# A change to a kernel

A Trainium2 kernel in Tile. Each change is traced through the code before it is run; then its result is given, and at the end why.

## The inputs

From the reference program:

~~~python
D_MODEL = 1024
BATCH = 1
SEQ = 1024
DEPTH = 2
DEC_BATCH = 8
DEC_SEQ = 1
PAST_LEN = 1024
PAGE_SIZE = 128
N_EVEN = (DEPTH + 1) // 2
N_ODD = DEPTH // 2
EPS = 1e-6
CONV_K = 4
ATT_HEADS = 8
ATT_HD = 64
ATT_W = ATT_HEADS * ATT_HD
ROT_DIM = ATT_HD // 4
ROPE_THETA = 500000.0
DILATION_PATTERNS = ((128, 1), (512, 4), (2048, 16))
WIN_MAX = max(w for w, _ in DILATION_PATTERNS)
SSD_HEADDIM = 64
SSD_INNER = D_MODEL
SSD_HEADS = SSD_INNER // SSD_HEADDIM
SSD_GROUPS = 2
SSD_STATE = 128
SSD_CHUNK = 128
SSD_CONV_CH = SSD_INNER + 2 * SSD_GROUPS * SSD_STATE
EVEN_SPLITS = (ATT_W, ATT_W, ATT_W, ATT_W, SSD_INNER, SSD_CONV_CH, SSD_HEADS)
EVEN_IN = sum(EVEN_SPLITS)
EVEN_MIX = ATT_W + SSD_INNER
MLSTM_INNER = 2 * D_MODEL
MLSTM_HEADS = 8
MLSTM_HD = MLSTM_INNER // MLSTM_HEADS
MLSTM_CHUNK = 128
ODD_SPLITS = (MLSTM_INNER, MLSTM_INNER, MLSTM_INNER, MLSTM_INNER, MLSTM_HEADS, MLSTM_HEADS, MLSTM_INNER)
ODD_IN = sum(ODD_SPLITS)
~~~

The reference program's inputs, by name, type and shape:

~~~text
x_prompt: float32 [1, 1024, 1024]
x_sample: float32 [8, 1, 1024]
cache_attn_k: float32 [1, 8, 1024, 8, 64]
cache_attn_v: float32 [1, 8, 1024, 8, 64]
state_ssd_conv: float32 [1, 8, 3, 1536]
state_ssd: float32 [1, 8, 16, 64, 128]
state_mlstm_conv: float32 [1, 8, 3, 4096]
state_mlstm_c: float32 [1, 8, 8, 256, 256]
state_mlstm_n: float32 [1, 8, 8, 256]
state_mlstm_m: float32 [1, 8, 8]
norm_w: float32 [2, 1024]
final_norm_w: float32 [1024]
w_in_even: float32 [1, 1024, 4624]
w_out_even: float32 [1, 1536, 1024]
ssd_conv_w: float32 [1, 4, 1536]
ssd_conv_b: float32 [1, 1536]
ssd_dt_bias: float32 [1, 16]
ssd_a_log: float32 [1, 16]
ssd_d: float32 [1, 16]
ssd_norm_w: float32 [1, 1024]
w_in_odd: float32 [1, 1024, 10256]
w_out_odd: float32 [1, 2048, 1024]
mlstm_conv_w: float32 [1, 4, 4096]
mlstm_conv_b: float32 [1, 4096]
mlstm_igate_b: float32 [1, 8]
mlstm_fgate_b: float32 [1, 8]
mlstm_norm_w: float32 [1, 2048]
~~~

## The kernel

This version passes the check below. Parts that the changes do not touch are left out, as marked.

~~~python
from collections import deque
from contextlib import ExitStack
import concourse.bass as bass
from concourse import mybir
F32 = mybir.dt.float32
F32R = mybir.dt.float32r
AF = mybir.ActivationFunctionType
ALU = mybir.AluOpType
AX = mybir.AxisListType
PSUM = bass.MemoryType.PSUM
DRAM = bass.MemoryType.DRAM
T = 1032
NP = 1024
NS = 8
CH = 344
W1 = 388
SLABS0 = 15
SLABS1 = 15
PS_MM = 3
EPS = 1e-6
PIECES = ((0, 256), (256, 256), (512, 520))
LOG1P = [1.0, 1.0 / 3, 1.0 / 5, 1.0 / 7, 1.0 / 9, 1.0 / 11, 1.0 / 13, 1.0 / 15]
def body(ctx, tc, I, O):
    nc = tc.nc
    V, A, G, PE = nc.vector, nc.scalar, nc.gpsimd, nc.tensor
    mult, add, sub, mx, mn = ALU.mult, ALU.add, ALU.subtract, ALU.max, ALU.min
    load = nc.sync.dma_start
    store = nc.sync.dma_start
    def pool(name, bufs=1, stack=ctx, **kw):
        return stack.enter_context(tc.tile_pool(name=name, bufs=bufs, **kw))
# ... lines 31 to 38 left out
    def scope(tag, slabs):
        st = ctx.enter_context(ExitStack())
        cur["stack"] = st
        cur["cst"] = pool("cst" + tag, 1, st)
        cur["sm"] = pool("sm" + tag, 2, st)
        cur["slab"] = pool("slab" + tag, slabs, st)
        return st
    def S(name, dt=F32):
        return cur["slab"].tile([128, 1040], dt, tag="S", name=name)
    def XS(name, dt=F32R):
        return xpool.tile([128, 1040], dt, tag="X", name=name)
    def EP(name, dt=F32):
        return cur["ep"].tile([128, 1040], dt, tag="E", name=name)
    def SM(name, shape, bufs=2, dt=F32):
        return cur["sm"].tile(shape, dt, tag=name, name=name, bufs=bufs)
    def MM(name="mm"):
        return ps.tile([128, 512], F32, tag="mm", name=name, bufs=PS_MM)
    def X(name="ax"):
        return ps.tile([128, 512], F32, tag="ax", name=name, bufs=8 - PS_MM)
    def TMP(name="tmp"):
        return tmpp.tile([128, 520], F32, tag="tmp", name=name)
    def D(name, shape):
        return dr.tile(shape, F32, name=name)
    def C(name, shape, src=None, p=None):
        t = (p or cur["cst"]).tile(shape, F32, name=name)
        if src is not None:
            load(t, src)
        return t
    def split(hi, lo, src, eng=V):
        A.copy(hi, src)
        eng.tensor_tensor(lo, src, hi.bitcast(F32), sub)
    def wsplit(src, n, th, tl, eng=V):
        raw = rawp.tile([128, 1040], F32, tag="raw", name="raw")
        load(raw[:, :n], src)
        split(th[:, :n], tl[:, :n], raw[:, :n], eng)
        return th, tl
    def mm3(out, terms):
        n = 3 * len(terms)
        i = 0
        for ah, al, bh, bl in terms:
            for l, r in ((ah, bh), (ah, bl), (al, bh)):
                PE.matmul(out, l, r, start=i == 0, stop=i == n - 1)
                i += 1
    class Weights:
        def __init__(self, srcs, engs=(V,)):
            self.engs = deque(engs)
            self.srcs = deque(srcs)
            self.ready = deque()
        def fetch(self):
            if self.srcs:
                src, n = self.srcs.popleft()
                p = cur["w"]
                th = p.tile([128, 1024], F32R, tag="wh", name="wh")
                tl = p.tile([128, 1024], F32R, tag="wl", name="wl")
                self.ready.append(wsplit(src, n, th, tl, self.engs[0]))
                self.engs.rotate(-1)
        def next(self, ahead=1):
            while len(self.ready) <= ahead and self.srcs:
                self.fetch()
            return self.ready.popleft()
    def proj_c(w, xh, xl, c):
        p = MM("pf")
        cs = slice(c * CH, (c + 1) * CH)
        terms = []
        for k in range(8):
            ws = slice(k * 128, (k + 1) * 128)
            terms.append((w[0][:, ws], w[1][:, ws], xh[k][:, cs], xl[k][:, cs]))
        mm3(p[:, :CH], terms)
        return p
    layer0 = scope("0", SLABS0)
    xs0 = [S(f"x{k}") for k in range(8)]
    for k in range(8):
        load(xs0[k][:, 0:256], I["xT"][:, k, 0:256])
    ident = C("ident", [128, 128], I["ident"], gcst)
    normw = C("normw", [128, 2, 8], I["normw"], gcst)
    ones = C("ones", [128, 128], None, gcst)
    G.memset(ones, 1.0)
# ... lines 116 to 120 left out
    def stat_r(acc, n, scale, post):
        p = X("pst")
        r = smg.tile([128, 8], F32, tag="str", name="str")
        cols = [(o, min(128, n - o)) for o in range(0, n, 128)]
        for j, (o, w) in enumerate(cols):
            PE.matmul(p[:w, j : j + 1], acc[:, o : o + w], ones[:, 0:1], start=True, stop=True)
        nb = n // 128
        for m, js in ((128, slice(0, nb)), (n % 128, slice(nb, nb + 1))):
            if m:
                rs = r[:m, js]
                V.tensor_scalar(rs, p[:m, js], scale, EPS, mult, add)
                G.tensor_tensor(rs, rs, mhalf[:m, js], ALU.pow)
                if post != 1.0:
                    V.tensor_scalar(rs, rs, post, None, mult)
        return r
    def r_bcast(r, n):
        out = []
        for c0 in range(0, n, 512):
            p = X("prb")
            for o in range(c0, min(n, c0 + 512), 128):
                w = min(128, n - o)
                dg = smg.tile([128, 128], F32, tag="dg", name="dg")
                V.tensor_scalar(dg[:w, :w], ident[:w, :w], r[:w, o // 128 : o // 128 + 1], None, mult)
                PE.matmul(p[:, o - c0 : o - c0 + w], ones[:w, :], dg[:w, :w], start=True, stop=True)
            out.append((c0, min(512, n - c0), p))
        return out
    def hsum(acc, src, first):
        if first:
            A.activation(acc, src, AF.Square)
        else:
            n = src.shape[-1]
            q = TMP("sq")
            A.activation(q[:, :n], src, AF.Square)
            V.tensor_tensor(acc, acc, q[:, :n], add)
    def scaled(t, src, wcol, pbs):
        for o, w, p in pbs:
            V.scalar_tensor_tensor(t[:, o : o + w], src[:, o : o + w], wcol, p[:, :w], mult, mult)
    def sink(src, wcol, pbs, hi, lo, eng=V, xs=None):
        n = src.shape[-1]
        t = TMP("xnt")
        scaled(t, src, wcol, pbs)
        split(hi, lo, t[:, :n], eng)
        if xs is not None:
            split(xs[:, 0:8], xs[:, 8:16], t[:, 512:520])
    def pairs(tiles):
        return lambda k, c0, w: tiles[k // 2][:, (k % 2) * 520 + c0 : (k % 2) * 520 + c0 + w]
    def gate_c(w, xh, xl, c, dst):
        p = proj_c(w, xh, xl, c)
        th = TMP("gth")
        A.activation(th[:, :CH], p[:, :CH], AF.Tanh, scale=0.5)
        V.scalar_tensor_tensor(dst, th[:, :CH], 1.0, p[:, :CH], add, mult)
    def conv_c(w, xh, xl, c, raw, samp):
        p = proj_c(w, xh, xl, c)
        if c < 2:
            A.copy(raw[:, 3 + c * CH : 3 + (c + 1) * CH], p[:, :CH])
        else:
            A.copy(raw[:, 3 + 2 * CH : 3 + NP], p[:, : CH - 8])
            V.tensor_copy(samp, p[:, CH - 8 : CH])
    def conv_tail(raw, o, w4, b1, tail):
        V.tensor_scalar(o[:, :NP], raw[:, 0:NP], w4[:, 0:1], b1, mult, add)
        for j in range(1, 4):
            V.scalar_tensor_tensor(o[:, :NP], raw[:, j : j + NP], w4[:, j : j + 1], o[:, :NP], mult, add)
        G.tensor_scalar(tail, raw[:, NP : NP + 3], 1.0, None, mult)
        A.activation(raw[:, :NP], o[:, :NP], AF.Tanh)
        V.scalar_tensor_tensor(o[:, :NP], raw[:, :NP], 1.0, o[:, :NP], add, mult)
    def conv_raw():
        raw = S("craw")
        G.memset(raw[:, 0:3], 0.0)
        return raw
    def conv_sample(raws, hist, w, b, n, outconv):
        y = SM("csy", [128, 12, 8], 1)[:, :n]
        t = SM("cst", [128, 12, 8], 1)[:, :n]
        def wb(j):
            return w[:, :, j : j + 1].broadcast_to([128, n, 8])
        V.tensor_tensor(y, hist[:, :, 0, :], wb(0), mult)
        for j in range(1, 4):
            src = hist[:, :, j, :] if j < 3 else raws
            V.tensor_tensor(t, src, wb(j), mult)
            V.tensor_tensor(y, y, t, add)
        V.tensor_tensor(y, y, b.unsqueeze(2).broadcast_to([128, n, 8]), add)
        A.activation(t, y, AF.Tanh)
        V.scalar_tensor_tensor(t, t, 1.0, y, add, mult)
# ... lines 203 to 205 left out
    def softplus_neg(x, n, neg):
# ... lines 207 to 210 left out
        A.activation(e, e, AF.Exp, scale=-1.0)
        V.tensor_scalar(a, e, 2.0, None, add)
        V.reciprocal(a, a)
        V.tensor_tensor(e, e, a, mult)
        V.tensor_tensor(u, e, e, mult)
        V.tensor_scalar(a, u, LOG1P[7], None, mult)
        for c in LOG1P[6:0:-1]:
            V.scalar_tensor_tensor(a, a, c, u, add, mult)
        V.scalar_tensor_tensor(a, a, LOG1P[0], e, add, mult)
        if neg:
            V.tensor_scalar(x, x, 0.0, None, mn)
            V.scalar_tensor_tensor(x, a, -2.0, x, mult, add)
        else:
            V.tensor_scalar(x, x, 0.0, None, mx)
            V.scalar_tensor_tensor(x, a, 2.0, x, mult, add)
    xh = [XS(f"xh{k}") for k in range(8)]
    xl = [XS(f"xl{k}") for k in range(8)]
    w1stack = ctx.enter_context(ExitStack())
    w1p = pool("w1p", 5, w1stack)
    def w1_fetch(g, j):
        th = w1p.tile([128, 2 * W1], F32R, tag="w1h", name="w1h")
        tl = w1p.tile([128, 2 * W1], F32R, tag="w1l", name="w1l")
        return wsplit(I["w1"][g, j], 2 * W1, th, tl)
    w1q = deque((g, j) for g in range(4) for j in range(4))
    w1r = deque(w1_fetch(*w1q.popleft()) for _ in range(2))
    for c0, n in PIECES[1:]:
        for k in range(8):
            load(xs0[k][:, c0 : c0 + n], I["xT"][:, k, c0 : c0 + n])
    for c0, n in PIECES:
        acc = TMP("acc")[:, :n]
        cs = slice(c0, c0 + n)
        for k in range(8):
            hsum(acc, xs0[k][:, cs], k == 0)
        pbs = r_bcast(stat_r(acc, n, 1.0 / 1024, 1.0), n)
        for k in range(8):
            sink(xs0[k][:, cs], normw[:, 0, k : k + 1], pbs, xh[k][:, cs], xl[k][:, cs])
        if c0 == 0:
            w1r.extend(w1_fetch(*w1q.popleft()) for _ in range(2))
    rot_c = C("rot_c", [128, 9, 16], I["rot_c"])
    rot_s = C("rot_s", [128, 9, 16], I["rot_s"])
    amask = S("amask")
    load(amask[:, :1024], I["amask"])
    dtr = C("dtr", [128, 9, 16])
    G.memset(dtr, 0.0)
    scw = C("scw", [128, 12, 4], I["scw"])
    scb = C("scb", [128, 12], I["scb"])
    G.tensor_scalar(scw, scw, 0.5, None, mult)
    G.tensor_scalar(scb, scb, 0.5, None, mult)
    dsk = C("dsk", [128, 8], I["dsk"])
    snw = C("snw", [128, 8], I["snw"])
    qd = D("qd", [8, 512])
    kd = D("kd", [8, 512])
    vd = D("vd", [8, 512])
    ad = D("ad", [4, 128, NP])
    zd = D("zd", [12, 128, T])
    aT = [None] * 4
    qT = [None] * 4
    kT = [None] * 4
    vt = [None] * 4
    side = deque()
    def pump(n=1):
        for _ in range(n):
            if side:
                side.popleft()()
    att_state = {}
    def att_a(g, i, h):
        n = 128 * (i + 1)
        hs = slice(h * 64, h * 64 + 64)
        P = S("P")
        st = SM("ast", [128, 4], 4)
# ... lines 281 to 292 left out
    def att_b(g, i, h):
        n = 128 * (i + 1)
        nb = -(-n // 512)
        hs = slice(h * 64, h * 64 + 64)
        P, st = att_state.pop((g, i, h))
        if h == 0:
            att_state["ao"] = SM("ao", [128, 128])
        ao = att_state["ao"]
        PT = S("PT")
# ... lines 302 to 324 left out
    def att_pump(n, limit):
        for _ in range(n):
            k = att_state.setdefault("pos", 0)
            if k > limit * 16 or k > len(att_seq):
                return
            if k < len(att_seq) and k < limit * 16:
                att_a(*att_seq[k])
            elif k < len(att_seq):
                return
            if k > 0:
                att_b(*att_seq[k - 1])
            att_state["pos"] = k + 1
    def qkv_block(g, b, wp):
        m = 128 if b < 8 else 8
        c0 = b * 128
        p = MM("pq")
        terms = []
        for k in range(8):
            wv = slice((k % 2) * W1, (k % 2) * W1 + W1)
            terms.append((xh[k][:, c0 : c0 + m], xl[k][:, c0 : c0 + m], wp[k // 2][0][:, wv], wp[k // 2][1][:, wv]))
        mm3(p[:m, :W1], terms)
        qk = SM("qk", [128, 4, 64], 3)
        A.copy(qk[:m].rearrange("p a b -> p (a b)"), p[:m, 0:256])
        V.tensor_copy(dtr[:m, b, 4 * g : 4 * g + 4], p[:m, 384:388])
        ra = SM("ra", [128, 4, 16])
        cb = rot_c[:m, b : b + 1, :].broadcast_to([m, 4, 16])
        s1 = rot_s[:m, b : b + 1, 0:8].broadcast_to([m, 4, 8])
        s2 = rot_s[:m, b : b + 1, 8:16].broadcast_to([m, 4, 8])
        G.tensor_tensor(ra[:m, :, 0:8], qk[:m, :, 8:16], s1, mult)
        G.tensor_tensor(ra[:m, :, 8:16], qk[:m, :, 0:8], s2, mult)
        G.tensor_tensor(qk[:m, :, 0:16], qk[:m, :, 0:16], cb, mult)
        G.tensor_tensor(qk[:m, :, 0:16], qk[:m, :, 0:16], ra[:m], add)
        if b < 8:
            V.tensor_copy(vt[g][:, c0 : c0 + 128], p[:, 256:384])
            store(O["ak"][c0 : c0 + 128, g * 128 : g * 128 + 128], qk[:, 2:4, :].rearrange("p a b -> p (a b)"))
            return qk
        gs = slice(g * 128, g * 128 + 128)
        vs = SM("vs", [8, 128])
        A.copy(vs, p[:8, 256:384])
        store(O["aks"][:, gs], qk[:8, 2:4, :].rearrange("p a b -> p (a b)"))
        store(O["avs"][:, gs], vs)
        store(qd[:, gs], qk[:8, 0:2, :].rearrange("p a b -> p (a b)"))
        store(kd[:, gs], qk[:8, 2:4, :].rearrange("p a b -> p (a b)"))
        store(vd[:, gs], vs)
    def qk_T(g, b, qk):
        c0 = b * 128
        pt = X("pqk")
        for j in range(2):
            PE.transpose(pt[:, j * 128 : j * 128 + 128], qk[:, 2 * j : 2 * j + 2, :].rearrange("p a b -> p (a b)"), ident)
        A.activation(qT[g][:, c0 : c0 + 128], pt[:, 0:128], AF.Copy, scale=-0.125)
        V.tensor_copy(kT[g][:, c0 : c0 + 128], pt[:, 128:256])
    for g in range(4):
        while len(w1r) < 4:
            w1r.append(w1_fetch(*w1q.popleft()))
        wp = [w1r.popleft() for _ in range(4)]
        qT[g], kT[g], vt[g] = S("qT"), S("kT"), S("vt")
        prev = None
        for b in range(9):
            qk = qkv_block(g, b, wp)
            if prev is not None:
                qk_T(g, b - 1, prev)
            prev = qk
            if b == 7 and w1q:
                w1r.append(w1_fetch(*w1q.popleft()))
            att_pump(2, g)
        store(
            O["av"].rearrange("(b p) f -> p b f", p=128)[:, :, g * 128 : g * 128 + 128],
            vt[g][:, :1024].rearrange("p (b f) -> p b f", b=8),
        )
    w1stack.close()
    wstack0 = ctx.enter_context(ExitStack())
    cur["w"] = pool("wp0", 2, wstack0)
    cur["ep"] = pool("ep0", 3, wstack0)
    wq0 = Weights([(I["wf"][f], 1024) for f in range(24)])
    dtb = C("dtb", [128, 16], I["dtb"].partition_broadcast(128))
    alog = C("alog", [128, 16], I["alog"].partition_broadcast(128))
    dtf = dtr.rearrange("p a b -> p (a b)")
    dta = C("dta", [128, 9, 16])
    dtaf = dta.rearrange("p a b -> p (a b)")
    acum = C("acum", [128, 128])
    nacum = C("nacum", [128, 128])
    wl = C("wl", [128, 128])
    dec = C("dec", [128, 128])
    acd = D("acd", [128, 128])
    def dt_prep():
        V.tensor_tensor(dtr, dtr, dtb.unsqueeze(1).broadcast_to([128, 9, 16]), add)
        softplus_neg(dtf, 144, False)
        A.activation(alog, alog, AF.Exp)
        V.tensor_scalar(alog, alog, -1.0, None, mult)
        V.tensor_tensor(dta, dtr, alog.unsqueeze(1).broadcast_to([128, 9, 16]), mult)
        pac = X("pac")
        PE.matmul(pac[:, 0:128], tri, dtaf[:, 0:128], start=True, stop=True)
# ... lines 417 to 424 left out
        act_sb = smg.tile([128, 128], F32, tag="dg", name="act_sb")
# ... lines 426 to 435 left out
    def dec_prep():
        for t, src in ((q_b, qd), (k_b, kd), (v_b, vd)):
            for hf in range(2):
                load(t[hf * 64 : hf * 64 + 64], src.rearrange("b (h d) -> (b h) d", d=64))
    def dec_k(j):
        t = S("dk")
        load(t[:, :1024], I["ck"][:, j * 1024 : j * 1024 + 1024])
        tv = t[:, :1024].rearrange("p (a b) -> p a b", b=64)
        G.tensor_tensor(tv, tv, q_b.unsqueeze(1).broadcast_to([128, 16, 64]), mult)
        V.reduce_sum(dsc[:, j * 16 : j * 16 + 16], tv, AX.X)
    def dec_soft():
        t = SM("dnk", [128, 64], 1)
        V.tensor_tensor(t, q_b, k_b, mult)
        V.reduce_sum(dsc[:, 128:129], t, AX.X)
        V.scalar_tensor_tensor(dsc, dsc, 0.125, decm, mult, add)
        V.reduce_max(dao[:, 65:66], dsc, AX.X)
        nm_ = SM("dnm", [128, 1], 1)
        V.tensor_scalar(nm_, dao[:, 65:66], -1.0, None, mult)
        A.activation(dsc, dsc, AF.Exp, bias=nm_, accum_out=dao[:, 64:65])
    def dec_v(j):
        t = S("dv")
        load(t[:, :1024], I["cv"][:, j * 1024 : j * 1024 + 1024])
        tv = t[:, :1024].rearrange("p (a b) -> p a b", b=128)
        G.tensor_tensor(tv, tv, dsc[:, 0:128].unsqueeze(1).broadcast_to([128, 8, 128]), mult)
        V.reduce_sum(dao[:, j * 8 : j * 8 + 8], tv, AX.X)
    def dec_fin():
# ... lines 462 to 473 left out
        store(attd.rearrange("b (h d) -> (b h) d", d=64), o2[:, 0:64])
        o3 = TMP("do3")[:8, :512]
        load(o3, attd)
        att_state["o3"] = o3
    def dec_fin2():
        o3 = att_state["o3"]
        p = X("pda")
        for g in range(4):
            PE.transpose(p[:, g * 8 : g * 8 + 8], o3[:, g * 128 : g * 128 + 128], ident[:8, :8])
        V.tensor_copy(asamp.rearrange("p a b -> p (a b)"), p[:, 0:32])
    dq = deque([dec_prep])
    dq.extend(lambda j=j: dec_k(j) for j in range(8))
    dq.append(dec_soft)
    dq.extend(lambda j=j: dec_v(j) for j in range(8))
    dq.append(dec_fin)
    def dpump(n):
        for _ in range(n):
            if dq:
                dq.popleft()()
    scs = C("scs", [128, 12, 3, 8], I["scs"])
    xbs = C("xbs", [128, 12, 8])
    cvo = C("cvo", [128, 12, 3])
    xbc = []
    for f in range(12):
# ... lines 498 to 500 left out
        for c in range(3):
            conv_c(w, xh, xl, c, raw, xbs[:, f])
            if f < 6:
                att_pump(1, 4)
            if f > 3:
                dpump(1)
        conv_tail(raw, o, scw[:, f], scb[:, f : f + 1], cvo[:, f])
        xbc.append(o)
        if f == 5:
            att_pump(20, 4)
        if f == 7:
            dt_prep()
    xy, bc = xbc[:8], xbc[8:]
    store(O["sconv"], cvo)
    st = C("ssdst", [128, 1040])
    ssd_state = {}
    def ssd_prep(c, g):
        tok = slice(c * 128, c * 128 + 128)
        g0 = c * 16 + g * 8
        E = EP("sE")[:, :1024]
        load(E, acd[g0 : g0 + 8, :].rearrange("h i -> (h i)").partition_broadcast(128))
        Ev = E.rearrange("p (h i) -> p h i", h=8)
        Bt, Ct = bc[g], bc[2 + g]
        Cev = None
        if c > 0:
            Ce = S("sC")
            Cev = Ce[:, :1024].rearrange("p (h i) -> p h i", h=8)
            A.activation(Ce[:, :1024], E, AF.Exp)
            V.tensor_tensor(Cev, Cev, Ct[:, tok].unsqueeze(1).broadcast_to([128, 8, 128]), mult)
        G.affine_select(Ev, Ev, [[0, 8], [1, 128]], ALU.is_ge, -1e30, base=0, channel_multiplier=-1)
        for h in range(8):
            A.activation(Ev[:, h], Ev[:, h], AF.Exp, bias=nacum[:, g0 + h : g0 + h + 1])
        pc = X("pcb")
        PE.matmul(pc[:, 0:128], Bt[:, tok], Ct[:, tok], start=True, stop=True)
        PE.transpose(pc[:, 128:256], Bt[:, tok], ident)
        V.tensor_tensor(Ev, Ev, pc[:, 0:128].unsqueeze(1).broadcast_to([128, 8, 128]), mult)
        bt = SM("sbt", [128, 128])
        A.copy(bt, pc[:, 128:256])
        px = X("pxt")
        for j in range(4):
            PE.transpose(px[:, j * 128 : j * 128 + 128], xy[4 * g + j][:, tok], ident)
        xx = S("sx")
        gi = slice(g0, g0 + 8)
        xd = xx[:, 0:512].rearrange("p (h d) -> p h d", h=8)
        xw = xx[:, 512:1024].rearrange("p (h d) -> p h d", h=8)
        pxv = px.rearrange("p (h d) -> p h d", h=8)
        V.tensor_tensor(xd, pxv, dtf[:, gi].unsqueeze(2).broadcast_to([128, 8, 64]), mult)
        V.tensor_tensor(xw, pxv, wl[:, gi].unsqueeze(2).broadcast_to([128, 8, 64]), mult)
        ssd_state[c, g] = (Ev, Cev, bt, xx, xd)
    def ssd_main(c, g):
        tok = slice(c * 128, c * 128 + 128)
        gi = slice(c * 16 + g * 8, c * 16 + g * 8 + 8)
        Ev, Cev, bt, xx, xd = ssd_state.pop((c, g))
        py = X("py")
        for j in range(4):
            for hh in range(2):
# ... lines 557 to 559 left out
                if c > 0:
                    PE.matmul(o, st[:, g * 512 + h * 64 : g * 512 + h * 64 + 64], Cev[:, h], start=False, stop=True)
        pl = X("psl")
        PE.matmul(pl, bt, xx[:, 512:1024], start=True, stop=True)
# ... lines 564 to 566 left out
        else:
            sv = sg.rearrange("p (h d) -> p h d", h=8)
            V.tensor_tensor(sv, sv, dec[:, gi].unsqueeze(2).broadcast_to([128, 8, 64]), mult)
            V.tensor_tensor(sg, sg, pl, add)
        for j in range(4):
            f = 4 * g + j
            V.scalar_tensor_tensor(xy[f][:, tok], xy[f][:, tok], dsk[:, f : f + 1], py[:, j * 128 : j * 128 + 128], mult, add)
    x_b = C("x_b", [128, 64])
    y_b = C("y_b", [128, 64])
# ... lines 576 to 581 left out
    def dss_prep():
# ... lines 583 to 590 left out
        t2 = smg.tile([128, 128], F32, tag="dg", name="dst2")[:64]
# ... lines 592 to 606 left out
    def dss_step(j):
        t = S("dst")
        load(t[:, :1024], I["sst"][:, j * 1024 : j * 1024 + 1024])
        xd = SM("dxd", [128, 8])
        V.tensor_scalar(xd, x_b[:, j * 8 : j * 8 + 8], dsc2[:, 0:1], None, mult)
        for u in range(2):
            o = TMP("dso")[:, :512]
            ov = o.rearrange("p (a b) -> p a b", b=128)
            tu = t[:, u * 512 : u * 512 + 512]
            tv = tu.rearrange("p (a b) -> p a b", b=128)
            G.tensor_tensor(ov, xd[:, 4 * u : 4 * u + 4].unsqueeze(2).broadcast_to([128, 4, 128]), B_b.unsqueeze(1).broadcast_to([128, 4, 128]), mult)
            V.scalar_tensor_tensor(tu, tu, dsc2[:, 1:2], o, mult, add)
            G.tensor_tensor(ov, tv, C_b.unsqueeze(1).broadcast_to([128, 4, 128]), mult)
            V.reduce_sum(y_b[:, j * 8 + 4 * u : j * 8 + 4 * u + 4], ov, AX.X)
        store(O["ssds"][:, j * 1024 : j * 1024 + 1024], t[:, :1024])
    def dss_fin():
        V.scalar_tensor_tensor(y_b, x_b, dsc2[:, 2:3], y_b, mult, add)
        store(syd.rearrange("b (h d) -> (b h) d", d=64), y_b)
        o3 = rawp.tile([128, 1040], F32, tag="raw", name="so3")[:8, :1024]
        load(o3, syd)
        att_state["o3"] = o3
    def dss_fin2():
        o3 = att_state["o3"]
        p = X("psy")
        for f in range(8):
            PE.transpose(p[:, f * 8 : f * 8 + 8], o3[:, f * 128 : f * 128 + 128], ident[:8, :8])
        for f in range(8):
            V.tensor_copy(xy[f][:, NP:T], p[:, f * 8 : f * 8 + 8])
    dq.append(dss_prep)
    dq.extend(lambda j=j: dss_step(j) for j in range(8))
    dq.insert(len(dq) - 5, dec_fin2)
    dq.extend([dss_fin, lambda: None, lambda: None, dss_fin2])
    h1d = D("h1d", [8, 128, T])
    yop = [([], []), ([], [])]
    aop = [([], []), ([], [])]
    bg = deque()
    def bpump(n):
        for _ in range(n):
            if bg:
                bg.popleft()()
    def mix_y(hv, alloc):
        n = 520 if hv else 512
        c0 = 512 * hv
        box = {}
        zs = deque()
        def zload(f):
            z = TMP("zl")
            load(z[:, :n], zd[f, :, c0 : c0 + n])
            zs.append(z)
        def gate(f):
            y = xy[f][:, c0 : c0 + n]
            if f == 0:
                zload(0)
            if f < 7:
                zload(f + 1)
            V.tensor_tensor(y, y, zs.popleft()[:, :n], mult)
            if f == 0:
                box["acc"] = SM("yac", [128, 520], 1)[:, :n]
            hsum(box["acc"], y, f == 0)
        def stat():
            box["r"] = stat_r(box["acc"], n, 0.25 / 1024, 0.5)
        def bcast():
            box["p"] = r_bcast(box["r"], n)
        def out(k):
            if k % 2 == 0:
                for u in range(2):
                    yop[hv][u].append(alloc(k // 2, u))
            hi, lo = (pairs(yop[hv][u])(k, 0, n) for u in range(2))
            sink(xy[k][:, c0 : c0 + n], snw[:, k : k + 1], box["p"], hi, lo)
        bg.extend(lambda f=f: gate(f) for f in range(8))
        bg.extend([stat, bcast])
        bg.extend(lambda k=k: out(k) for k in range(8))
    def mix_att(hv, src):
        n = 520 if hv else 512
        for p in range(2):
            for u in range(2):
                aop[hv][u].append(XS("ao"))
            r, hi, lo = (t.rearrange("p (j t) -> p j t", j=2)[:, :, :n] for t in (src(p), aop[hv][0][p], aop[hv][1][p]))
            split(hi, lo, r)
    def out_f(wq, nk, ops, hv, res, dst):
        n = 520 if hv else 512
        r = rawp.tile([128, 1040], F32, tag="raw", name="res")
# ... lines 689 to 692 left out
        for i in range(nk):
            w, o = wq(i)
            for c0, m, p in pieces:
                ah, al = (ops[hv][u](i, c0, m) for u in range(2))
                ws = slice(o, o + 128)
                for q, (wt, at) in enumerate(((w[0], ah), (w[0], al), (w[1], ah))):
                    PE.matmul(p[:, :m], wt[:, ws], at, start=i == 0 and q == 0, stop=i == nk - 1 and q == 2)
        for c0, m, p in pieces:
            V.tensor_tensor(dst[:, c0 : c0 + m], p[:, :m], r[:, c0 : c0 + m], add)
        return dst[:, :n]
    def wstream(wts):
        st_ = {"n": 0}
        def get(i):
            if st_["n"] % 8 == 0:
                st_["w"] = wts.next()
            o = (st_["n"] % 8) * 128
            st_["n"] += 1
            return st_["w"], o
        return get
    sq = deque((c, g) for c in range(8) for g in range(2))
    pend = deque()
    def ssd_pump(n=1):
        for _ in range(n):
            if sq:
                k = sq.popleft()
                ssd_prep(*k)
                pend.append(k)
            if len(pend) > 1 or (pend and not sq):
                ssd_main(*pend.popleft())
    wqo = Weights([(I["wo0"][j], 1024) for _ in range(2) for j in range(12)])
    gA = []
    ssd_pump(1)
    for f in range(12):
        w = wq0.next()
        if f == 8:
            ssd_pump(20)
            while pend:
                ssd_main(*pend.popleft())
            store(O["ssd"], st[:, :1024])
            mix_y(0, lambda k, u: S("mh", F32R) if u == 0 or k == 0 else EP("ml", F32R))
        if f == 11:
            wqo.fetch()
        for c in range(3):
            t = TMP("gz")
            c0 = c * CH
            if f >= 8:
                a = TMP("al")
                n = min(CH, NP - c0)
                load(a[:, :n], ad[f - 8, :, c0 : c0 + n])
                if c == 2:
                    G.tensor_scalar(a[:, n:CH], asamp[:, f - 8], 1.0, None, mult)
            gate_c(w, xh, xl, c, t[:, :CH])
            if f < 8:
                store(zd[f][:, c0 : c0 + CH], t[:, :CH])
                if c < 2 or f < 2:
                    ssd_pump(1)
                dpump(1)
                continue
            if f % 2 == 0 and c == 0:
                gA.append(S("gA"))
            if c < 2:
                o = (f % 2) * 520 + c0
                n = min(CH, 512 - c0)
                V.scalar_tensor_tensor(gA[-1][:, o : o + n], t[:, :n], 0.5, a[:, :n], mult, mult)
            if c > 0:
                n = max(512 - c0, 0)
                V.scalar_tensor_tensor(t[:, n:CH], t[:, n:CH], 0.5, a[:, n:CH], mult, mult)
                store(zd[f][:, c0 + n : c0 + CH], t[:, n:CH])
            bpump(2)
    bpump(40)
    mix_att(0, lambda p: gA[p])
    def operand(hv, u):
        def f(i, c0, w):
            if i < 8:
                return pairs(yop[hv][u])(i, c0, w)
            return pairs(aop[hv][u])(i - 8, c0, w)
        return f
    xsm = gcst.tile([128, 8, 16], F32R, name="xsm")
    hacc = st
    xh1, xl1 = [], []
    def xn1_piece(hv, src):
        n = 520 if hv else 512
        c0 = 512 * hv
        box = {}
        def stat():
            box["r"] = stat_r(hacc[:, hv * 520 : hv * 520 + n], n, 1.0 / 1024, 1.0)
        def bcast():
            box["p"] = r_bcast(box["r"], n)
        def out(k):
            if hv == 0:
                xh1.append(XS(f"yh{k}"))
                xl1.append(XS(f"yl{k}"))
            hi, lo = (t[k][:, c0 : c0 + n] for t in (xh1, xl1))
            sink(src(k)[:, :n], normw[:, 1, k : k + 1], box["p"], hi, lo, G if hv and k % 2 else V, xsm[:, k] if hv else None)
        bg.extend([stat, bcast])
        bg.extend(lambda k=k: out(k) for k in range(8))
    def h1_reload(k):
        t = rawp.tile([128, 1040], F32, tag="raw", name="h1r")
        load(t[:, :512], h1d[k][:, 0:512])
        return t
    def attB(p):
        r = rawp.tile([128, 1040], F32, tag="raw", name="atB")
        load(r.rearrange("p (j t) -> p j t", j=2), zd[8 + 2 * p : 10 + 2 * p, :, 512:T].rearrange("j p t -> p j t"))
        return r
    h1 = None
    ops = [[operand(hv, u) for u in range(2)] for hv in range(2)]
    wst = wstream(wqo)
    for hv in range(2):
        n = 520 if hv else 512
        c0 = 512 * hv
        if hv:
            h1 = [S("h1") for _ in range(4)]
        for f in range(8):
            dst = pairs(h1)(f, 0, n) if hv else None
            dst = out_f(wst, 12, ops, hv, I["xT"][:, f, c0 : c0 + n], dst)
            store(h1d[f][:, c0 : c0 + n], dst)
            hsum(hacc[:, hv * 520 : hv * 520 + n], dst, f == 0)
            if hv == 0:
                dpump(4)
                if f == 0:
                    dpump(40)
                    mix_y(1, lambda k, u: S("mh", F32R))
                if f < 7:
                    bpump(3)
                if f == 5:
                    mix_att(1, attB)
            elif f == 1:
                xn1_piece(0, h1_reload)
            if hv and f > 1:
                bpump(2)
    xn1_piece(1, lambda k: pairs(h1)(k, 0, 520))
    bpump(40)
    xh, xl = xh1, xl1
    wstack0.close()
    layer0.close()
    layer1 = scope("1", SLABS1)
    cur["w"] = pool("wp1", 2, layer1)
    wq1 = Weights([(I[n_][h, j], 1024) for h in range(8) for n_, cnt in (("wq", 4), ("wz", 2)) for j in range(cnt)])
    gb = C("gb", [128, 16], I["gb"].partition_broadcast(128))
    wgr = C("wgr", [128, 8, 16], I["wg"])
    wgs = cur["cst"].tile([128, 8, 32], F32R, name="wgs")
    split(wgs[:, :, 0:16], wgs[:, :, 16:32], wgr)
    mnw = C("mnw", [128, 16], I["mnw"])
    G.tensor_scalar(mnw, mnw, 0.5, None, mult)
    mcw = C("mcw", [128, 32, 4], I["mcw"])
    mcb = C("mcb", [128, 32], I["mcb"])
    G.tensor_scalar(mcw, mcw, 0.5, None, mult)
    G.tensor_scalar(mcb, mcb, 0.5, None, mult)
# ... lines 841 to 858 left out
    def gates_c(c):
        p = MM("pg")
        cs = slice(c * CH, (c + 1) * CH)
        for k in range(8):
            PE.matmul(p[:32, :CH], wgs[:, k], xh[k][:, cs], start=k == 0, stop=False)
            PE.matmul(p[:32, :CH], wgs[:, k], xl[k][:, cs], start=False, stop=k == 7)
        A.copy(g32[:32, cs], p[:32, :CH])
    def gates():
        pgt = X("pgt")
        for b in range(8):
            PE.transpose(pgt[:, b * 32 : b * 32 + 32], g32[:32, b * 128 : b * 128 + 128], ident[:32, :32])
        PE.transpose(pgt[:8, 256:288], g32[:32, NP:T], ident[:32, :32])
        for m, bs, cs in ((128, slice(0, 8), slice(0, 256)), (8, slice(8, 9), slice(256, 288))):
            pv = pgt[:m, cs].rearrange("p (b q) -> p b q", q=32)
            nb = bs.stop - bs.start
            for t, o in ((ig, 0), (lf, 8)):
                V.tensor_copy(t[:m, bs], pv[:, :, o : o + 8])
                V.tensor_tensor(t[:m, bs], t[:m, bs], pv[:, :, 16 + o : 24 + o], add)
                V.tensor_tensor(t[:m, bs], t[:m, bs], gb[:m, o : o + 8].unsqueeze(1).broadcast_to([m, nb, 8]), add)
        softplus_neg(lff, 72, True)
        for g in range(4):
# ... lines 880 to 937 left out
    def head_norm(x, d, m, half):
        V.reciprocal(d[:, 1:2], d[:, 0:1])
        if half != 1.0:
            V.tensor_scalar(d[:, 1:2], d[:, 1:2], half, None, mult)
        bs = SM("mbs", [128, 8], 3)[:m]
        V.bn_stats(bs[:, 0:6], x)
        V.bn_aggr(bs[:, 6:8], bs[:, 0:6])
        V.tensor_scalar(d[:, 2:3], bs[:, 7:8], d[:, 1:2], d[:, 1:2], mult, mult)
        G.tensor_scalar(d[:, 2:3], d[:, 2:3], EPS, None, add)
        G.tensor_tensor(d[:, 2:3], d[:, 2:3], mhalf[:m, 0:1], ALU.pow)
        G.tensor_tensor(d[:, 2:3], d[:, 2:3], d[:, 1:2], mult)
        V.tensor_scalar(x, x, bs[:, 6:7], d[:, 2:3], sub, mult)
    def ml_prep(hd, c):
        h = hd["h"]
        tok = slice(c * 128, c * 128 + 128)
        ix = c * 8 + h
        E = SM("mE", [128, 128], 3)
# ... lines 955 to 976 left out
        tok = slice(c * 128, c * 128 + 128)
# ... lines 978 to 1000 left out
    def ml_out(hd, c):
        h = hd["h"]
        tok = slice(c * 128, c * 128 + 128)
        x = hd["x", c]
        pH = X("mH")
        for j in range(2):
            PE.transpose(pH[:, j * 128 : j * 128 + 128], x[:, j * 128 : j * 128 + 128], ident)
        hT = SM("mhT", [128, 2, 128])
        for j in range(2):
            V.scalar_tensor_tensor(hT[:, j], pH[:, j * 128 : j * 128 + 128], mnw[:, 2 * h + j : 2 * h + j + 1], hd["z"][j][:, tok], mult, mult)
        store(hTd[2 * h : 2 * h + 2, :, tok].rearrange("j p t -> p j t"), hT)
    def dml_group(g):
# ... lines 1013 to 1049 left out
        def step(j):
# ... lines 1051 to 1053 left out
            for e in range(4):
                es = slice(e * 256, e * 256 + 256)
                dd = j * 4 + e
                V.scalar_tensor_tensor(t[:, es], vb[:, 0:256], kw[:, dd : dd + 1], t[:, es], mult, add)
# ... lines 1058 to 1062 left out
        def fin():
# ... lines 1064 to 1075 left out
            for h2 in range(2):
                for j in range(2):
                    t_ = 2 * (2 * g + h2) + j
                    pv = ph[:, j * 16 : j * 16 + 16].rearrange("p (b h) -> p h b", h=2)[:, h2]
                    V.scalar_tensor_tensor(hss[:, t_], pv, mnw[:, t_ : t_ + 1], szs[:, t_], mult, mult)
        side.extend(lambda j=j: step(j) for j in range(8))
        side.extend([lambda: None, lambda: None, fin])
    wvp = deque((h, j) for h in range(8) for j in range(4))
    wvr = deque()
    def wv_fetch(n):
        for _ in range(n):
            h, j = wvp.popleft()
            wvr.append(wsplit(I["wvo"][h, j], 1024, S("wvh", F32R), S("wvl", F32R), G))
    def vo_block(hd, c, wv):
        p = MM("pvo")
        g, h2 = divmod(hd["h"], 2)
        if c < 8:
            terms = []
            for k in range(8):
                o = (k % 2) * 512
                terms.append((xh[k][:, c * 128 : c * 128 + 128], xl[k][:, c * 128 : c * 128 + 128], wv[k // 2][0][:, o : o + 512], wv[k // 2][1][:, o : o + 512]))
            mm3(p, terms)
            vv = SM("mvv", [128, 257])
# ... lines 1099 to 1103 left out
        else:
            for k in range(8):
                o = (k % 2) * 512
                for u in range(2):
                    PE.matmul(p[:16], xsm[:, k], wv[k // 2][u][:, o : o + 512], start=k == 0 and u == 0, stop=k == 7 and u == 1)
            vo8 = TMP("vo8")[:, :512]
            A.copy(vo8[:16], p[:16])
            for u in range(2):
                for j in range(2):
                    store(svo[u, j, g, :, h2], vo8[u * 8 : u * 8 + 8, j * 256 : j * 256 + 256])
    def mstage(hd, c):
        if c < 8:
            ml_prep(hd, c)
        if 1 <= c <= 8:
            ml_main(hd, c - 1)
        if 2 <= c <= 9:
            ml_out(hd, c - 2)
    def head_end(hd):
        h = hd["h"]
        for j in range(2):
            store(O["mc"][h, j * 128 : j * 128 + 128], hd["C"][:, j, 0:256])
        V.tensor_scalar(nout[:, 2 * h : 2 * h + 2], hd["C"][:, :, 256], 0.5, None, mult)
    tail = deque()
    for h in range(8):
        g, h2 = divmod(h, 2)
        hd = {"h": h}
        qk = []
        for jj in range(2):
            raws = [conv_raw(), conv_raw()]
            if h == 0 and jj == 0:
                wts = [wq1.next(1), wq1.next(0)]
                for c in range(3):
                    for u in range(2):
                        conv_c(wts[u], xh, xl, c, raws[u], mxs[:, u])
                    gates_c(c)
                gates()
            for u in range(2):
                j = 2 * jj + u
                t_ = 4 * h + j
                if h or jj:
                    w = wq1.next()
                    for c in range(3):
                        conv_c(w, xh, xl, c, raws[u], mxs[:, j])
                    if tail:
                        tail.popleft()()
                o = S("cout")
                conv_tail(raws[u], o, mcw[:, t_], mcb[:, t_ : t_ + 1], mcv[:, t_])
                qk.append(o)
            pump(2)
        while tail:
            tail.popleft()()
        hd["q"], hd["k"] = qk[0:2], qk[2:4]
        wv_fetch(2)
# ... lines 1157 to 1160 left out
        for j in range(2):
            w = wq1.next()
            t2 = S("msz")
            for c in range(3):
                gate_c(w, xh, xl, c, t2[:, c * CH : (c + 1) * CH])
            V.tensor_copy(szs[:, 2 * h + j], t2[:, NP:T])
            hd["z"].append(t2)
            wv_fetch(1)
            pump()
        wv = [wvr.popleft() for _ in range(4)]
        hd["C"] = SM("Cst", [128, 2, 257])
        for c in range(9):
            vo_block(hd, c, wv)
            if c == 1:
                p = X("pms")
                PE.transpose(p[:32, 0:128], t.rearrange("p a b -> p (a b)"), ident)
                t2 = SM("mst2", [32, 128], 1)
                V.tensor_copy(t2, p[:32, 0:128])
                for j in range(4):
                    store(sqk[j // 2, g, :, h2, (j % 2) * 128 : (j % 2) * 128 + 128], t2[j * 8 : j * 8 + 8])
            mstage(hd, c)
            pump()
        tail.append(lambda hd=hd: mstage(hd, 9))
        tail.append(lambda hd=hd: head_end(hd))
        if h2 == 1:
            tail.append(lambda g=g: dml_group(g))
    wqf = Weights([(I["wo1"][f][:, o * 1024 : o * 1024 + 1024], 1024) for _ in range(2) for f in range(8) for o in range(2)], (G,))
    def hT_half(hv, mh, ml, ks):
        n = 520 if hv else 512
        for k in ks:
            al = S if hv and k < 3 else XS
            mh.append(al("oh", F32R))
            ml.append(al("ol", F32R))
            r = rawp.tile([128, 1040], F32, tag="raw", name="hld")
            rv, hi, lo = (t.rearrange("p (j t) -> p j t", j=2) for t in (r, mh[k], ml[k]))
            load(rv[:, :, :512], hTd[2 * k : 2 * k + 2, :, 512 * hv : 512 * hv + 512].rearrange("j p t -> p j t"))
            if hv:
                G.tensor_scalar(rv[:, :, 512:520], hss[:, 2 * k : 2 * k + 2], 1.0, None, mult)
            split(hi[:, :, :n], lo[:, :, :n], rv[:, :, :n])
    mixA, mixB = ([], []), ([], [])
    wqf.fetch()
    hT_half(0, *mixA, range(1))
    wqf.fetch()
    hT_half(0, *mixA, range(1, 7))
    while tail:
        tail.popleft()()
    hT_half(0, *mixA, range(7, 8))
    store(O["mn"], nout)
    store(O["mconv"], mcv)
    yacc = S("yacc")
    box = {}
    def fin_norm(hv):
        n = 520 if hv else 512
        c0 = 512 * hv
        y2 = box[hv]
        def stat():
            box["r"] = stat_r(yacc[:, hv * 520 : hv * 520 + n], n, 1.0 / 1024, 1.0)
        def bcast():
            box["p"] = r_bcast(box["r"], n)
        def one(k):
            t = TMP("fin")
            scaled(t, pairs(y2)(k, 0, n), fnw[:, k : k + 1], box["p"])
            store(O["yT"][:, k, c0 : c0 + n], t[:, :n])
        bg.extend([stat, bcast])
        bg.extend(lambda k=k: one(k) for k in range(8))
    ops = [[pairs(m) for m in mixA], [pairs(m) for m in mixB]]
    wst = wstream(wqf)
    for hv in range(2):
        n = 520 if hv else 512
        c0 = 512 * hv
        y2 = box[hv] = [S("y2") for _ in range(4)]
        for f in range(8):
            dst = out_f(wst, 16, ops, hv, h1d[f][:, c0 : c0 + n], pairs(y2)(f, 0, n))
            hsum(yacc[:, hv * 520 : hv * 520 + n], dst, f == 0)
            pump(2)
            bpump(2)
            if hv == 0 and f == 6:
                pump(40)
                hT_half(1, *mixB, range(3))
            if hv == 0 and f == 7:
                wqf.fetch()
                hT_half(1, *mixB, range(3, 5))
                wqf.fetch()
                hT_half(1, *mixB, range(5, 8))
        fin_norm(hv)
    bpump(40)
def host_inputs(inp):
    import numpy as np
# ... lines 1249 to 1252 left out
    def cols(v, n):
        return c(v.reshape(n, 128).T)
    x = np.concatenate([g["x_prompt"][0], g["x_sample"][:, 0]], 0)
    d["xT"] = c(x.T.reshape(8, 128, T).transpose(1, 0, 2))
    d["normw"] = c(g["norm_w"].reshape(2, 8, 128).transpose(2, 0, 1))
    d["fnw"] = cols(g["final_norm_w"], 8)
    we = g["w_in_even"][0]
    w1 = []
    for p in range(4):
        s = slice(p * 128, p * 128 + 128)
        w1.append(np.concatenate([we[:, 0:512][:, s], we[:, 512:1024][:, s], we[:, 1024:1536][:, s], we[:, 4608 + 4 * p : 4612 + 4 * p]], 1))
    w1 = np.stack(w1)
    d["w1"] = c(w1.reshape(4, 4, 2, 128, W1).transpose(0, 1, 3, 2, 4).reshape(4, 4, 128, 2 * W1))
    def ftiles(w):
        k, n = w.shape
        return w.reshape(k // 128, 128, n // 128, 128).transpose(2, 1, 0, 3).reshape(n // 128, 128, k)
# ... lines 1269 to 1278 left out
    d["ddp"] = c(np.tile(dd, 8).reshape(128, 1))
# ... lines 1280 to 1289 left out
    def count(dist):
        return ((dist >= 0) & (dist <= 128)).astype(int) + ((dist >= 0) & (dist <= 512) & (dist % 4 == 0)) + ((dist >= 0) & (dist <= 2048) & (dist % 16 == 0))
    def lnc(dist):
        n = count(dist)
        return np.where(n > 0, np.log(np.maximum(n, 1)), -1e30).astype(f32)
# ... lines 1295 to 1310 left out
    for h in range(8):
        e = slice(h * 256, h * 256 + 256)
        q, k, v, o = (wi[:, j * 2048 : (j + 1) * 2048][:, e] for j in range(4))
        wq.append(ftiles(np.concatenate([q, k], 1)))
        wz.append(ftiles(wi[:, 8208:10256][:, e]))
        wvo.append(np.concatenate([v, o], 1).reshape(4, 2, 128, 512).transpose(0, 2, 1, 3).reshape(4, 128, 1024))
    d["wq"], d["wz"], d["wvo"] = c(np.stack(wq)), c(np.stack(wz)), c(np.stack(wvo))
    d["wg"] = c(wi[:, 8192:8208].reshape(8, 128, 16).transpose(1, 0, 2))
    d["gb"] = c(np.concatenate([g["mlstm_igate_b"][0], g["mlstm_fgate_b"][0]]))
    d["wo1"] = c(ftiles(g["w_out_odd"][0]))
# ... lines 1321 to 1334 left out
OUTS = {
# ... lines 1336 to 1382 left out
def kernel(**inputs):
# ... lines 1384 to 1389 left out
    feed, I, O = {}, {}, {}
    for n, a in arrays.items():
        feed["in_" + n] = a
        I[n] = nc.dram_tensor("in_" + n, a.shape, F32, kind="ExternalInput").ap()
    for n, shape in OUTS.items():
        O[n] = nc.dram_tensor("out_" + n, shape, F32, kind="ExternalOutput").ap()
# ... lines 1396 to 1400 left out
~~~

## The check

Each version is built for the chip and then run in the instruction-level simulator with its race detector on. The run must end, and the outputs must be finite and agree with the reference within bounds. A version can fail by a data race, a semaphore race, a deadlock, NaN or inf, wrong values, a read of memory that it has not written, or a refusal by the build. The simulator fills memory that was never written with NaN and refuses most reads of bytes that still belong to an earlier tile. Tile gives a tile its slot at its first write; tiles of one tag take their slots in the order in which the code first writes them, while other ready work may be reordered; a deadlock over slots is found when the kernel is built.

## Change 1, to the kernel above

~~~diff
--- before.py
+++ after.py
@@ -232,20 +232,37 @@
         tl = w1p.tile([128, 2 * W1], F32R, tag="w1l", name="w1l")
         return wsplit(I["w1"][g, j], 2 * W1, th, tl)
     w1q = deque((g, j) for g in range(4) for j in range(4))
-    w1r = deque(w1_fetch(*w1q.popleft()) for _ in range(2))
+    w1r = deque()
+    bg = deque()
+    def bpump(n):
+        for _ in range(n):
+            if bg:
+                bg.popleft()()
+    def xn0_piece(c0, n):
+        cs = slice(c0, c0 + n)
+        box = {}
+        def square(k):
+            if k == 0:
+                box["acc"] = TMP("acc")[:, :n]
+            hsum(box["acc"], xs0[k][:, cs], k == 0)
+        def stat():
+            box["r"] = stat_r(box["acc"], n, 1.0 / 1024, 1.0)
+        def bcast():
+            box["p"] = r_bcast(box["r"], n)
+        def out(k):
+            sink(xs0[k][:, cs], normw[:, 0, k : k + 1], box["p"], xh[k][:, cs], xl[k][:, cs])
+        bg.extend(lambda k=k: square(k) for k in range(8))
+        bg.extend([stat, bcast])
+        bg.extend(lambda k=k: out(k) for k in range(8))
+    for c0, n in PIECES:
+        xn0_piece(c0, n)
+    bpump(8)
+    for _ in range(4):
+        w1r.append(w1_fetch(*w1q.popleft()))
     for c0, n in PIECES[1:]:
         for k in range(8):
             load(xs0[k][:, c0 : c0 + n], I["xT"][:, k, c0 : c0 + n])
-    for c0, n in PIECES:
-        acc = TMP("acc")[:, :n]
-        cs = slice(c0, c0 + n)
-        for k in range(8):
-            hsum(acc, xs0[k][:, cs], k == 0)
-        pbs = r_bcast(stat_r(acc, n, 1.0 / 1024, 1.0), n)
-        for k in range(8):
-            sink(xs0[k][:, cs], normw[:, 0, k : k + 1], pbs, xh[k][:, cs], xl[k][:, cs])
-        if c0 == 0:
-            w1r.extend(w1_fetch(*w1q.popleft()) for _ in range(2))
+    bpump(10)
     rot_c = C("rot_c", [128, 9, 16], I["rot_c"])
     rot_s = C("rot_s", [128, 9, 16], I["rot_s"])
     amask = S("amask")
@@ -387,6 +404,8 @@
             if b == 7 and w1q:
                 w1r.append(w1_fetch(*w1q.popleft()))
             att_pump(2, g)
+            if g == 0 and b < 4:
+                bpump(9)
         store(
             O["av"].rearrange("(b p) f -> p b f", p=128)[:, :, g * 128 : g * 128 + 128],
             vt[g][:, :1024].rearrange("p (b f) -> p b f", b=8),
@@ -526,7 +545,7 @@
             Ce = S("sC")
             Cev = Ce[:, :1024].rearrange("p (h i) -> p h i", h=8)
             A.activation(Ce[:, :1024], E, AF.Exp)
-            V.tensor_tensor(Cev, Cev, Ct[:, tok].unsqueeze(1).broadcast_to([128, 8, 128]), mult)
+            G.tensor_tensor(Cev, Cev, Ct[:, tok].unsqueeze(1).broadcast_to([128, 8, 128]), mult)
         G.affine_select(Ev, Ev, [[0, 8], [1, 128]], ALU.is_ge, -1e30, base=0, channel_multiplier=-1)
         for h in range(8):
             A.activation(Ev[:, h], Ev[:, h], AF.Exp, bias=nacum[:, g0 + h : g0 + h + 1])
@@ -639,11 +658,6 @@
     h1d = D("h1d", [8, 128, T])
     yop = [([], []), ([], [])]
     aop = [([], []), ([], [])]
-    bg = deque()
-    def bpump(n):
-        for _ in range(n):
-            if bg:
-                bg.popleft()()
     def mix_y(hv, alloc):
         n = 520 if hv else 512
         c0 = 512 * hv
@@ -746,7 +760,6 @@
                 store(zd[f][:, c0 : c0 + CH], t[:, :CH])
                 if c < 2 or f < 2:
                     ssd_pump(1)
-                dpump(1)
                 continue
             if f % 2 == 0 and c == 0:
                 gA.append(S("gA"))
@@ -759,6 +772,7 @@
                 V.scalar_tensor_tensor(t[:, n:CH], t[:, n:CH], 0.5, a[:, n:CH], mult, mult)
                 store(zd[f][:, c0 + n : c0 + CH], t[:, n:CH])
             bpump(2)
+            dpump(1)
     bpump(40)
     mix_att(0, lambda p: gA[p])
     def operand(hv, u):
@@ -808,12 +822,12 @@
             store(h1d[f][:, c0 : c0 + n], dst)
             hsum(hacc[:, hv * 520 : hv * 520 + n], dst, f == 0)
             if hv == 0:
-                dpump(4)
-                if f == 0:
+                dpump(3)
+                if f == 1:
                     dpump(40)
                     mix_y(1, lambda k, u: S("mh", F32R))
                 if f < 7:
-                    bpump(3)
+                    bpump(4)
                 if f == 5:
                     mix_att(1, attB)
             elif f == 1:
@@ -1184,7 +1198,7 @@
         tail.append(lambda hd=hd: head_end(hd))
         if h2 == 1:
             tail.append(lambda g=g: dml_group(g))
-    wqf = Weights([(I["wo1"][f][:, o * 1024 : o * 1024 + 1024], 1024) for _ in range(2) for f in range(8) for o in range(2)], (G,))
+    wqf = Weights([(I["wo1"][f][:, o * 1024 : o * 1024 + 1024], 1024) for _ in range(2) for f in range(8) for o in range(2)], (V, G))
     def hT_half(hv, mh, ml, ks):
         n = 520 if hv else 512
         for k in ks:
~~~

### Trace

1. The hunks, in order.
   - Startup: `w1r` starts empty. `bg`/`bpump` move up. `xn0_piece` queues 18 closures per piece (tags tmp, str, dg, PSUM ax). Four `w1_fetch` calls come early.
   - `qkv` loop: `bpump(9)` for g = 0, b < 4.
   - `ssd_prep`: the `Cev` multiply moves from `V` to `G`.
   - The later `bg` definition is removed.
   - Gate loop: `dpump(1)` leaves the f < 8 branch and is placed after `bpump(2)`, so it runs for f ≥ 8.
   - First output half: `dpump(3)`, `mix_y(1)` at f == 1, `bpump(4)`.
   - `wqf`: subtract engines (V, G).

2. Does every normalised column exist before its block reads it? The queue holds 3 × 18 = 54 closures. `bpump(8)` runs the squares of columns 0–255, and `bpump(10)` runs their stat, bcast and eight outs.
   - Blocks b = 0 and 1 read columns 0–127 and 128–255, which are written.
   - After b = 0, nine closures run: eight squares and the stat of piece 1. After b = 1, its bcast and eight outs run, giving columns 256–511 before b = 2 and b = 3.
   - After b = 2 and b = 3, piece 2 follows the same way, giving 512–1031 before b = 4. The last block, b = 8, reads 1024–1031.
   - 8 + 10 + 36 = 54, so `bg` is empty for later users. The suspicion closes on `if g == 0 and b < 4: bpump(9)`.

3. Do the closures capture the right values? `c0`, `n`, `cs` and `box` are local to each `xn0_piece` call, and `k=k` binds the index. The loads of columns 256–1031 stand before the squares that read them, so the dependence is recorded in code order.

4. Is anything held too long by the deferral? `acc` goes from square to stat within one pump of nine, or for piece 0 across `w1_fetch`, which takes `raw` and not `tmp`. `box["r"]` lives across one block, and no other `stat_r` lies between. `box["p"]` lives inside one pump. The `att_pump(2, 0)` calls return at once, since k = 0 is not below limit 0. Slab slots are 8 (`xs0`) + `amask` + three of group 0 = 12 of 15. The `w1` tiles reach four, then five at b == 7, against `pool("w1p", 5, ...)`. These close.

5. Is the `G` multiply legal? `Cev` is a view of slab `Ce`, and `Ct` is one of the `bc` slabs, so both lie in SBUF. The Trainium skill's GPSIMD page bars only PSUM from that engine. The product is per partition, the `A` exponential before it is another engine with a tracked dependence, and `affine_select` next to it on Pool touches `Ev`. It closes.

6. The `dq` order must be counted. Before the gate loop the queue has `dec_prep`, eight `dec_k`, `dec_soft`, eight `dec_v` and `dec_fin`: 19 entries. The conv loop pumps three times for each f from 4 to 11, 24 in all, so it empties. Then `dss_prep` and eight steps are added (9 entries), and `dq.insert(len(dq) - 5, dec_fin2)` puts `dec_fin2` at index 4. The order is `dss_prep`, steps 0, 1, 2, `dec_fin2`, steps 3–7, `dss_fin`, two blanks, `dss_fin2`: 14 entries.

7. When does `dec_fin2` now run, and who reads what it writes? It writes `V.tensor_copy(asamp.rearrange("p a b -> p (a b)"), p[:, 0:32])`. Before the change, the fifth pump fell at f = 1, c = 1. Now f < 8 reaches `continue` with no pump.
   - f = 8, c = 0: `dss_prep`.
   - f = 8, c = 1: step 0.
   - f = 8, c = 2: step 1.
   - f = 9, c = 0: step 2.
   - f = 9, c = 1: `dec_fin2`.

   The reader is `if c == 2: G.tensor_scalar(a[:, n:CH], asamp[:, f - 8], 1.0, None, mult)`. At f = 8, c = 2, c0 = 688 and n = min(344, 336) = 336, so it copies `asamp[:, 0]` into `a[:, 336:344]`. It stands three pumps before the writer in code order.

8. Could something else write `asamp` earlier, or could the scheduler move the writer up? The printed lines hold one write, in `dec_fin2`; the line that makes `asamp` is left out. Dependences follow the order of tracing, so the later copy becomes a write after a read and cannot move in front. No dpump between the queue's extension and f = 8 exists either, since `ssd_pump` and `bpump` serve other queues. The read therefore meets bytes without a writer. Even an unseen initial fill would not supply head group 0's sample attention to `zd[8]`. For f = 9, c = 2 the write is in place, so only the first f suffers.

9. Slab pressure from the later steps: iteration 9 (f = 10, c = 2) may hold eight `xy`, five `mh`/`ml` slabs and two `gA`, 15 of 15, while step 6 asks for `dst`. `mix_att(0, ...)` frees `gA` and takes X-tag tiles, so whether work passes the waiting load depends on scheduling; `tmp`, which also holds `do3` up to f = 9, has an unprinted count. This stays possible, not shown.

10. The tail of the queue: after 12 pumps one blank and `dss_fin2` remain, and `dpump(3)` at f = 0 runs them. `mix_y(1)` at f == 1 then reads `xy[f][:, NP:T]` written. Its 18 closures drain with `bpump(4)` by f = 5. This closes on those counts.

11. `(V, G)` alternates the subtract on SBUF tiles `raw`, `wh` and `wl`. Both engines take it, and `engs.rotate(-1)` only cycles the pair.

12. Ranking: the read of `asamp[:, 0]` at f = 8, c = 2 before `dec_fin2` exists is fixed by code order on every schedule. The slab squeeze is only possible. The forecast is a read of memory that was never written. An unseen fill of `asamp` would turn it into wrong values, and a build that stops earlier over slots is the lesser alternative.

Verdict before the run: it reads memory that it has not written, or goes out of bounds (chance of passing: 4 in 100).

### Result

The version read memory that it had not written, or went out of bounds.

~~~text
RuntimeError: Attempt to read data for sbuf tensor asamp_3203 (id: 424) accessed memory that's uninitialized
~~~

## Trying a fix

Steps 6 to 8 found this fault. The message's `asamp_3203` (id 424) is the tile read by `G.tensor_scalar` at f = 8, c = 2, before `dec_fin2` writes it. Putting `dec_fin2` first in `dq` makes the pump at f = 8, c = 0 write it.

~~~diff
--- before.py
+++ after.py
@@ -654,5 +654,5 @@
     dq.append(dss_prep)
     dq.extend(lambda j=j: dss_step(j) for j in range(8))
-    dq.insert(len(dq) - 5, dec_fin2)
+    dq.appendleft(dec_fin2)
     dq.extend([dss_fin, lambda: None, lambda: None, dss_fin2])
     h1d = D("h1d", [8, 128, T])
~~~

The copy now precedes all four reads of `asamp`, and `dec_fin` has run by then, so `do3` is ready and still the value of `att_state["o3"]`. The queue keeps 14 entries; only `dss_prep` and steps 0 to 2 move one pump later, step 3 onward stays. `do3` is released sooner than in the failing version, which was built. Slot pressure hardly changes. A second value fault or race behind the first remains a small risk. Chance of passing: 89 in 100.

The patched version passed the check.

The run confirms that `dec_fin2` at the head of `dq` supplies `asamp` before all four reads, and that the slots suffice in the build; the patched version was not run on a chip. The patch cures the fault and keeps the pumps where the change put them. It gives up one pump of lead for `dss_prep` and steps 0 to 2. A direct `dec_fin2()` in the `if f == 8:` block, with the insert removed, would also precede the reads.

## Why change 1 failed

The deciding rule comes from the code and the message: a writer traced after its reader supplies it nothing. Before the change the fifth pump fell at f = 1, c = 1, which protected the read.

A chip (not run) would be harmed: stale bytes would multiply the sample columns stored to `zd[8]`, which `attB` reloads.

The trace in hindsight. Steps 6 to 8 decided it, and step 8 reached the real cause. Step 8 allowed for an unseen fill of `asamp`; the message shows that its bytes were uninitialized at the read. Step 9's slab doubt is settled for the build and the simulator by the patched version: the ninth pump, at f = 10, c = 2, is still step 6, asking for a slab beside the same 15, and it passed. The `do3` part of step 9 rested on an unprinted `tmp` count; the patched version holds that tile up to f = 8, c = 0 and passed too. Steps 2 to 5, 10 and 11 concern lines the patched version keeps.

To carry over. When a pump of a deferred-work queue is moved, added or removed, recount at which point each queued closure now runs, and compare that with the first reader of whatever the closure writes.
